# A change to a kernel

A Trainium2 kernel in raw Bass. Each change is traced through the code before it is run; then its result is given, and at the end why.

## The inputs

From the reference program:

~~~python
D_MODEL = 1024
BATCH = 1
SEQ = 512
DEPTH = 2
DEC_BATCH = 8
DEC_SEQ = 4
PAST_LEN = 1024
PAGE_SIZE = 128
D_MIX = D_MODEL
A_WIDTH = D_MIX // 2
A_HD = 64
A_HEADS = A_WIDTH // A_HD
A_KV = 2
A_G = A_HEADS // A_KV
CMP_BLOCK = 64
TOPK = 16
WINDOW = 512
Q_BLOCK = 64
ROPE_THETA = 10000.0
FORCE = float(A_G + 1)
M_WIDTH = D_MIX - A_WIDTH
M_HEADS = 4
M_DV = M_WIDTH // M_HEADS
M_DK = M_DV // 2
M_CHUNK = 64
D_FF = ((8 * D_MODEL) // 3 + 127) // 128 * 128
CONV_W = 3
EPS = 1e-6
IN_SPLITS = (A_HEADS * A_HD, 2 * A_KV * A_HD, 2 * A_KV * A_HD, 2 * A_KV * A_HD, 3 * A_HEADS,
             M_HEADS * M_DK, M_HEADS * M_DK, M_WIDTH, M_WIDTH, 2 * M_HEADS)
IN_WIDTH = sum(IN_SPLITS)
kernel_name = 'nsa_mlstm_convffn_hybrid_step'
F32 = jnp.float32
~~~

The reference program's inputs, by name, type and shape:

~~~text
x_prompt: float32 [1, 512, 1024]
x_sample: float32 [8, 4, 1024]
cache_cmp_kv: float32 [2, 80, 128, 2, 2, 64]
cache_sel_kv: float32 [2, 80, 128, 2, 2, 64]
cache_win_kv: float32 [2, 8, 512, 2, 2, 64]
state_mlstm_C: float32 [2, 8, 4, 64, 128]
state_mlstm_n: float32 [2, 8, 4, 64]
state_mlstm_m: float32 [2, 8, 4]
state_ffn_conv: float32 [2, 8, 2, 2816]
page_table: int32 [8, 8]
c_prompt: float32 [1, 1024]
c_sample: float32 [8, 1024]
norm1_g: float32 [2, 1024]
norm2_g: float32 [2, 1024]
w_mod: float32 [2, 1024, 6144]
b_mod: float32 [2, 6144]
w_in: float32 [2, 1024, 2848]
b_if: float32 [2, 8]
mlstm_norm_g: float32 [2, 512]
w_out: float32 [2, 1024, 1024]
w_up: float32 [2, 1024, 5632]
w_conv: float32 [2, 3, 2816]
b_conv: float32 [2, 2816]
w_down: float32 [2, 2816, 1024]
final_g: float32 [1024]
~~~

## The kernel

This version passes the check below. Parts that the changes do not touch are left out, as marked.

~~~python
import numpy as np
import concourse.bass as bass
from concourse import mybir
from contextlib import ExitStack
D = 1024
SEQ = 512
DEPTH = 2
NB = 8
NT = 4
PAST = 1024
PAGE = 128
N_PHYS = 80
HD = 64
AH = 8
KV = 2
AG = AH // KV
BLK = 64
WINDOW = 512
MH = 4
DK = 64
DV = 128
FF = 2816
EPS = 1e-6
KC = D // 128
TS = NB * NT
TT = SEQ + TS
HALF = TT // 2
PT_ = SEQ // 128
NPG = PAST // PAGE
NEG = -1e30
C_Q, C_KC, C_KS, C_KW, C_G = 0, 512, 768, 1024, 1280
C_MQ, C_MK, C_MV, C_MO, C_IF = 1304, 1560, 1816, 2332, 2844
IN_W = 2852
VA = DV + 1
IN_PARTS = [[(1024, 280), (2840, 8)]] + [[(c, 256)] for c in (1304, 1560, 512, 768, 0, 256, 1816, 2072, 2328, 2584)]
N_SLAB_IN = len(IN_PARTS)
IN_WIDE = [sum(w for _, w in parts) for parts in IN_PARTS]
I_MK, I_MV, I_MO = 2, 7, 9
# ... lines 39 to 74 left out
    tb, tt = np.arange(TS) // NT, np.arange(TS) % NT
# ... lines 76 to 106 left out
def trunk_program(nc, A, O):
# ... lines 108 to 112 left out
    X = mybir.AxisListType.X
# ... lines 114 to 116 left out
    with ctx:
        def sb(name, shape, dt=F):
            return ctx.enter_context(nc.sbuf_tensor(name, shape, dt))
# ... lines 120 to 128 left out
        at, K = 0, {}
# ... lines 130 to 132 left out
        ident, ones = K["ident"], K["ones"]
        def view(name, pattern, **kw):
            return K[name].rearrange(pattern, **kw)
        cos, sin = view("cos", "p (t d) -> p t d", t=5), view("sin", "p (t d) -> p t d", t=5)
        xT = sb("xT", [128, KC, TT])
        xnT = sb_both("xnT", [128, KC, TT])
        NSLAB = 3
        slab = [sb_both(f"slab{i}", [128, 4096]) for i in range(NSLAB)]
        big = sb_both("big", [128, 12288])
        proj = big[:, 0:PT_ * IN_W].rearrange("p (t n) -> p t n", t=PT_)
# ... lines 143 to 150 left out
        rows_bc = sb("rows_bc", [128, 512 + 8 + 128])
        rstd = sb("rstd", [128, TT])
        gates = sb("gates", [128, PT_, 24])
# ... lines 154 to 159 left out
        ps = [ctx.enter_context(nc.psum_tensor(f"ps{i}", [128, 512], F)) for i in range(8)]
# ... lines 161 to 192 left out
        ifg, lf, Gc = w(5, 8), w(5, MH), w(5, MH)
        ms_, gabs, dg = lf, Gc, sb("last_max_diagonal", [MH, MH])[:, :]
# ... lines 195 to 209 stand in the diff
        Pq = xnT[:, 4:8, 0:SEQ]
        PTc_now = big[:, PT_ * IN_W:PT_ * IN_W + SEQ]
# ... lines 212 to 223 left out
        ROUNDS = [(0, 0, 0), (0, 0, 1), (1, 0, 0), (1, 0, 1), (0, 1, 0), (1, 1, 0)]
        SOFT = [(0, 0), (1, 0), (0, 1), (1, 1)]
# ... lines 226 to 254 left out
        w.at = 2 * TT
# ... lines 256 to 259 left out
        w.at = 6656
        ulrow = w(FF)
        csrow = ulrow
        class Signal:
# ... lines 264 to 266 left out
            def at(self, k, L=0, j=0):
                k = k + self.credit
# ... lines 269 to 275 stand in the diff
        pro_silu, pro_ct = ctx.enter_context(nc.semaphore("c_silu")), ctx.enter_context(nc.semaphore("c_transposed"))
# ... lines 277 to 281 left out
        stored = ctx.enter_context(nc.semaphore("outputs_stored"))
# ... lines 283 to 293 left out
        def slab_loads(stage, i, L, j=0):
            s, m = i % NSLAB, PARTS[stage]
            return L * (16 * dmas[s]) + j * (16 * m) + 16 * (first_dma[stage, s] + m * (i // NSLAB + 1))
        MODS = [(s, 0, c) for s, c in zip((0, 1, 2, 3), range(4))]
        MOD_FIRST = []
        for L in range(DEPTH):
# ... lines 300 to 306 left out
        mod_acc, mod_copy, mod_t, mod_add = (sig("mod_accumulated", len(MODS)), sig("mod_part_copied", len(MODS)),
# ... lines 308 to 314 left out
        bc_in = ctx.enter_context(nc.semaphore("layer_gains_loaded"))
# ... lines 316 to 319 left out
            def at(self, k, L=0):
                return self.whole.at(k + self.before, L if self.L is None else self.L)
# ... lines 322 to 332 left out
        IN_ACT = [(i, t) for i in range(N_SLAB_IN) for t in range(4) if i >= I_MO or (i < I_MV and t % 2 == 0)]
        IN_DVE = [(i, t) for i in range(N_SLAB_IN) for t in range(5) if (i, t) not in IN_ACT]
        in_acc = sig("in_accumulated", N_IN)
        in_act, in_dve, in_ds = sig("in_copied_act", len(IN_ACT)), sig("in_copied_dve", len(IN_DVE)), sig("in_decode_copied", N_SLAB_IN)
# ... lines 337 to 340 left out
        mo_g = sig("output_gates_scaled", 1)
        h_sq = sig("head_squares", MH)
# ... lines 343 to 349 stand in the diff
        cm_pe, cm_dve, cm_exp = sig("cmp_means_scores_probsT", 3), sig("cmp_means_shift_probs_probsT_copied", 4), sig("cmp_exp", 1)
        cm_mean, cm_s, cm_t = [Part(cm_pe, n) for n in range(3)]
        cm_meanc, cm_sub, cm_p, cm_tc = [Part(cm_dve, n) for n in range(4)]
        a_s, a_min, a_exp, a_rden = (sig("attn_scores", 64), sig("attn_min", 64), sig("attn_exp", 64),
# ... lines 354 to 367 left out
        d_max, d_exp = sig("dec_max", 4), sig("dec_exp", 4)
# ... lines 369 to 374 stand in the diff
        win_kept = ctx.enter_context(nc.semaphore("window_rows_and_states_stored"))
# ... lines 376 to 397 left out
        def bc(ap, axis, n):
            a = ap.unsqueeze(axis)
            shape = list(a.shape)
            shape[axis] = n
            return a.to_broadcast(shape)
# ... lines 403 to 413 left out
        def _(sp):
# ... lines 415 to 432 left out
            for L in range(DEPTH):
# ... lines 434 to 444 left out
                def load_in_slab(i):
                    wd, at = IN_WIDE[i], 0
                    dst = raw_in(i).rearrange("p (k n) -> p k n", k=8)
# ... lines 448 to 491 left out
                def up_copies(c, q):
                    dst = slab[(2, 0)[c]][:, :]
                    dst = dst.rearrange("p (k h n) -> p k h n", k=8, h=2)
                    return [(dst[:, :, h, :], wup[L, :, :, h, q]) for h in range(2)]
                def down_copies(row, n):
                    dst = slab[1][:, 0:2 * n * D].rearrange("p (k n) -> p k n", n=D)
# ... lines 498 to 505 left out
        def _(pe):
            mm, tr = nc.tensor.matmul, nc.tensor.transpose
# ... lines 508 to 551 left out
            def mod_turn(g, bank):
                pe.wait_ge(mod_copy.sem, mod_copy.at(g + 1))
                if g:
                    pe.wait_ge(mod_add.sem, mod_add.at(g))
                tr(bank[:, 128:256], modp[g % 2], ident).then_inc(mod_t.sem, 1)
# ... lines 557 to 566 left out
            for L in range(DEPTH):
# ... lines 568 to 588 left out
                def gate_rows():
# ... lines 590 to 592 left out
                    tr(ps[7][0:MH, 0:TS], RT[0:TS, 4, 0, :], idn(TS)).then_inc(gt_dT.sem, 1)
# ... lines 594 to 600 left out
                def head_pair(n):
# ... lines 602 to 608 left out
                    for t in range(PT_):
                        ins = tr(ps[(5, 7)[n % 2]][:, 128 * t:128 * t + 128], proj[:, t, c:c + 128], ident)
                    ins.then_inc(mt_tr.sem, 1)
                def heads_decode():
# ... lines 613 to 621 stand in the diff
                    else:
# ... lines 623 to 633 left out
                    for t in range(3 if i == 0 else 0, 5):
# ... lines 635 to 649 left out
                        if (i, t) in beside:
# ... lines 651 to 662 stand in the diff
                        pe.wait_ge(ml_E.sem, ml_E.at(4 * h, L))
                    mm(ps[0][:, :], view("onehot", "p (h n) -> p h n", h=MH)[0:MH, h, :], Grow, start=True, stop=True).then_inc(ml_g.sem, 1)
                    g0 = MOD_FIRST[L] + 2 * h
                    for i in range(PT_):
                        n = 128 * (PT_ - i)
                        if h * 4 + i >= 2:
                            pe.wait_ge(ml_W.sem, ml_W.at(h * 4 + i - 1, L))
# ... lines 670 to 680 stand in the diff
                        pe.wait_ge(ml_Cc.sem, ml_Cc.at(h, L))
                    wo = [0, 512, 896, 1152]
                    va = C_MV + VA * h
                    for t in range(PT_):
                        o_ = ps[3][:, VA * t:VA * t + VA] if t < 3 else ps[4][:, 0:VA]
                        for i in range(t + 1):
                            mm(o_, W[:, wo[i] + 128 * (t - i):wo[i] + 128 * (t - i) + 128], proj[:, i, va:va + VA],
                               start=i == 0, stop=i == t)
                    for i in range(PT_):
# ... lines 690 to 734 stand in the diff
                        u = 2 * s + k
                        pe.wait_ge(a_w.sem, a_w.at(u + 1, L))
                        if s:
                            copied = (a_tca, a_tcd)[k]
                            pe.wait_ge(copied.sem, copied.at(s, L))
# ... lines 740 to 742 left out
                def values(n):
                    g, br = n // 2, n % 2
                    pe.wait_ge(a_tca.sem, a_tca.at(4 * n + 4, L))
                    pe.wait_ge(a_tcd.sem, a_tcd.at(4 * n + 4, L))
                    if n == 0:
                        pe.wait_ge(cm_sub.sem, cm_sub.at(1, L))
# ... lines 749 to 757 left out
                    if br == 1:
                        if g == 0:
# ... lines 760 to 771 stand in the diff
                            ins = tr(ps[7][0:64, 128 * t:128 * t + 128], cS[:, 64 * t:64 * t + 64], ident)
# ... lines 773 to 776 left out
                    if g < MOD_FIRST[L + 1]:
                        if s in (5, 9, 13, 17):
                            if g == MOD_FIRST[L] + 8:
                                pe.wait_ge(cm_tc.sem, cm_tc.at(1, L))
                            pe.wait_ge(mod_add.sem, mod_add.at(g))
# ... lines 782 to 785 left out
                pe.drain().then_inc(stage_done, 1)
                pe.wait_ge(stage_done, stage_end(8, L))
# ... lines 788 to 827 left out
                def turn_keys(r, b):
                    j, br, half = ROUNDS[r]
# ... lines 830 to 834 left out
                    if e >= 2:
                        copied = (d_kta, d_ktd)[b % 2]
                        pe.wait_ge(copied.sem, copied.at(e // 2, L))
                    if r == 5 and b < 2:
                        copied = (d_pta, d_ptd)[b]
# ... lines 840 to 843 left out
                def score(r):
                    j, br, half = ROUNDS[r]
# ... lines 846 to 855 left out
                def turn_probs(u):
                    j, br = SOFT[u]
# ... lines 858 to 877 left out
                def values_of(u):
                    j, br = SOFT[u]
# ... lines 880 to 1103 left out
        def _(act):
# ... lines 1105 to 1117 left out
            def modulated(m, hi, hi_s, shift, between=None):
# ... lines 1119 to 1124 left out
                A_(fr(hi_s), xnT[:, :, SEQ:TT], ACT.Copy).then_inc(x_hi.sem, 1)
# ... lines 1126 to 1133 left out
            def mod_out(g, bank):
                act.wait_ge(mod_acc.sem, mod_acc.at(g + 1))
                A_(modp[g % 2], bank[:, 0:128], ACT.Copy).then_inc(mod_copy.sem, 1)
            def split_in(i, L):
# ... lines 1138 to 1140 left out
                A_(fr(hiW[i % 2][:, 0:8 * IN_WIDE[i]]), raw_in(i), ACT.Copy).then_inc(i_hi.sem, 1)
# ... lines 1142 to 1144 left out
            for L in range(DEPTH):
# ... lines 1146 to 1151 left out
                def gate_exps():
# ... lines 1153 to 1155 left out
                    A_(RT[0:TS, 4, 3, :], RT[0:TS, 4, 3, :], ACT.Exp)
                def heads(n):
                    act.wait_ge(mt_tr.sem, mt_tr.at(n + 1, L))
                    if n < 4:
# ... lines 1160 to 1165 stand in the diff
                    f_, kw_ = (ACT.Sigmoid, {}) if i >= I_MO else (ACT.Copy, {"scale": DK ** -0.5} if i == I_MK else {})
                    if i == 1:
                        gate_log()
                    for t in range(PT_):
# ... lines 1170 to 1173 left out
                        for d, p_ in in_copies(i, proj[:, t, :], ps[n % 4][:, :]):
                            ins = A_(d, p_, f_, **kw_)
# ... lines 1176 to 1181 stand in the diff
                        ins = A_(d, p_, ACT.Copy, **kw_)
                    ins.then_inc(in_ds.sem, 1)
# ... lines 1184 to 1187 left out
                    if i == 6:
                        act.wait_ge(in_dve.sem, in_dve.at(IN_DVE.index((0, 4)) + 1, L))
# ... lines 1190 to 1192 left out
                act.wait_ge(in_dve.sem, in_dve.at(len(IN_DVE), L))
                drain()
                A_(proj_s[:, C_MO:C_MO + 512], proj_s[:, C_MO:C_MO + 512], ACT.Sigmoid)
# ... lines 1196 to 1203 stand in the diff
                        ins = A_(hsq, proj[:, t, C_MV + VA * h:C_MV + VA * h + DV], ACT.Square,
                                 accum_out=hvar[:, 4 * h + t:4 * h + t + 1])
                        drain()
                    ins.then_inc(h_sq.sem, 1)
                wo = [0, 512, 896, 1152]
                for h in range(MH):
# ... lines 1210 to 1217 left out
                    if h == 0:
                        act.wait_ge(d_cmt.sem, d_cmt.at(1, L))
                        kt = ps[7][:, 0:128].rearrange("p (l b h n) -> p l b h n", l=4, h=2, n=2)
# ... lines 1221 to 1246 stand in the diff
                        u = 2 * s + k
                        act.wait_ge(a_min.sem, a_min.at(u + 1, L))
# ... lines 1249 to 1252 left out
                def turned(s):
# ... lines 1254 to 1257 left out
                    A_(probs_at(n, 0, t), ps[4][:, 0:128 * t + 128].rearrange("p (i q) -> p i q", q=128),
                       ACT.Copy).then_inc(a_tca.sem, 1)
                def group_out(g):
                    act.wait_ge(a_o.sem, a_o.at(g + 1, L))
# ... lines 1262 to 1267 stand in the diff
                        exp(s + 2)
                    if s % 8 == 1 and s >= 9:
# ... lines 1270 to 1274 left out
                act.drain().then_inc(stage_done, 1)
                act.wait_ge(stage_done, stage_end(8, L))
                for n in range(4):
                    act.wait_ge(mx_t.sem, mx_t.at(n + 1, L))
                    A_(xnT[:, 4 + n, 0:SEQ], ps[n][:, :], ACT.Copy).then_inc(mx_c.sem, 1)
                def keys_out(r, b):
                    act.wait_ge(d_kt.sem, d_kt.at(4 * r + b + 1, L))
                    A_(KT[:, r % 2, b, :], ps[0][:, :], ACT.Copy).then_inc(d_kta.sem, 1)
                def exp(u):
                    act.wait_ge(d_max.sem, d_max.at(u + 1, L))
                    S_ = scores_at(*SOFT[u])
                    A_(S_, S_, ACT.Exp, bias=small[:, 8 + u:9 + u], accum_out=small[:, 12 + u:13 + u]).then_inc(d_exp.sem, 1)
                def probs_out(u):
# ... lines 1288 to 1291 left out
                    A_(PTs[0:TS, 8, :], ps[7][0:TS, 128:256], ACT.Copy).then_inc(d_pta.sem, 1)
                act.wait_ge(ms_E.sem, ms_E.at(1, L))
                A_(Es, Es, ACT.Exp, bias=Rst[:, 0:1]).then_inc(ms_W.sem, 1)
# ... lines 1295 to 1301 left out
                A_(PTd[:, :, :].rearrange("p j n -> p (j n)"), ps[5][:, 0:256], ACT.Copy).then_inc(d_ctc.sem, 1)
# ... lines 1303 to 1337 left out
                def split_w(q, cd, wait=True):
                    src = slab[(2, 0)[q % 4 // 2]][:, :].rearrange("p (k h n) -> p k h n", k=8, h=2)
# ... lines 1340 to 1403 left out
        def _(dve):
# ... lines 1405 to 1452 left out
            def mod_sum(g, bank):
                _, l_, c = MODS[g]
                dve.wait_ge(mod_t.sem, mod_t.at(g + 1))
                tt(modT[:, 4 * c:4 * c + 4, :], bank[:, 128:256].rearrange("p (q r) -> p q r", q=4)[:, :, 0:9],
                   bc(colsA[:, 48 * l_ + 4 * c:48 * l_ + 4 * c + 4], 2, 9), ALU.add).then_inc(mod_add.sem, 1)
# ... lines 1458 to 1473 left out
            for L in range(DEPTH):
# ... lines 1475 to 1552 left out
                def rotations(i):
                    if i in (3, 4, 5, 7, 8):
                        dve.wait_ge(in_act.sem, in_act.at(IN_ACT.index((min(i, 6), 2)) + 1, L))
# ... lines 1556 to 1560 left out
                    if i == 5:
                        dve.drain().then_inc(roped.sem, 1)
                    if i in (7, 8):
# ... lines 1564 to 1570 stand in the diff
                    if i == 1:
                        gate_log()
                    for t in range(PT_):
                        if (i, t) in IN_DVE:
# ... lines 1575 to 1578 left out
                            ins.then_inc(in_dve.sem, 1)
                        if (i, t) == (1, 3):
                            gate_difference()
                        if (i, t) == (2, 1):
# ... lines 1583 to 1588 stand in the diff
                        ins = stt(d, p_, DK ** -0.5, d, ALU.mult, ALU.add) if i == I_MK else tt(d, d, p_, ALU.add)
                    ins.then_inc(in_dve.sem, 1)
# ... lines 1591 to 1601 stand in the diff
                    for i in range(PT_):
                        ins = tt(E[:, wo[i]:wo[i] + 128], ps[0][:, 128 * i:128 * i + 128], K["causalT"], ALU.add)
# ... lines 1604 to 1606 left out
                    for i in range(PT_):
                        n = 128 * (PT_ - i)
                        dve.wait_ge(ml_qk.sem, ml_qk.at(4 * h + i + 1, L))
# ... lines 1610 to 1615 stand in the diff
                    n3 = ps[3][:, 0:3 * VA].rearrange("p (t d) -> p t d", d=VA)
                    stt(hden[:, 0:3], n3[:, :, DV], -1.0, RT[:, 0:3, 2, h], ALU.mult, ALU.max)
                    stt(hden[:, 3:4], ps[4][:, DV:VA], -1.0, RT[:, 3, 2, h:h + 1], ALU.mult, ALU.max)
                    drain()
                    tt(hden[:, 0:3], hden[:, 0:3], n3[:, :, DV], ALU.max)
                    tt(hden[:, 3:4], hden[:, 3:4], ps[4][:, DV:VA], ALU.max)
                    drain()
                    V.reciprocal(hden, hden)
                    drain()
# ... lines 1625 to 1683 stand in the diff
                        u = 2 * s + k
                        x = ps[2 * (s % 2) + k][:, 0:nk]
                        dve.wait_ge(a_s.sem, a_s.at(u + 1, L))
                        V.tensor_tensor_reduce(x, x, K["later"][:, SEQ - nk:SEQ], 1.0, 3.0e38, ALU.add, ALU.min,
                                               nmin[:, u:u + 1]).then_inc(a_min.sem, 1)
                def inverse(s):
                    dve.wait_ge(a_exp.sem, a_exp.at(2 * s + 2, L))
                    V.reciprocal(rden[:, 2 * s:2 * s + 2], den[:, 2 * s:2 * s + 2]).then_inc(a_rden.sem, 1)
                def turned(s):
# ... lines 1693 to 1695 left out
                        dve.wait_ge(a_pv.sem, a_pv.at(n - 1, L))
# ... lines 1697 to 1710 stand in the diff
                    g = MOD_FIRST[L] + 8 + (s - 8) // 4
                    if s in (8, 12, 16, 20) and g < MOD_FIRST[L + 1]:
                        mod_sum(g, ps[7])
                dve.drain().then_inc(stage_done, 1)
                dve.wait_ge(stage_done, stage_end(8, L))
# ... lines 1716 to 1722 left out
                for k in range(KV):
                    h_ = slice(64 * k, 64 * k + 64)
# ... lines 1725 to 1740 left out
                red(small[:, 0:2], ps[7][:, 0:32].rearrange("p (j n) -> p j n", j=2), X, ALU.max, negate=True).then_inc(d_csub.sem, 1)
# ... lines 1742 to 1748 left out
                def scores_out(r):
                    j, br, half = ROUNDS[r]
# ... lines 1751 to 1808 left out
                for s_ in range(2):
                    h_ = slice(64 * s_, 64 * s_ + 64)
# ... lines 1811 to 1830 left out
                for s_ in range(2):
                    h_ = slice(64 * s_, 64 * s_ + 64)
# ... lines 1833 to 1908 left out
                def split_w(q, cd):
                    src = slab[(2, 0)[q % 4 // 2]][:, :].rearrange("p (k h n) -> p k h n", k=8, h=2)
# ... lines 1911 to 2005 left out
        def _(pool):
# ... lines 2007 to 2012 left out
            for dst, src in ((rowsA[0:96, :], r8(A["b_mod"])), (rowsA[96:112, :], r8(A["norm1_g"])), (rowsA[112:128, :], r8(A["norm2_g"])),
# ... lines 2014 to 2017 left out
                pool.dma_start(dst, src).then_inc(rows_in, 16)
            def load_gains(L):
                for dst, src in ((rows_bc[:, 0:512], A["mlstm_norm_g"][L, :].partition_broadcast(128)),
                                 (rows_bc[:, 512:520], A["b_if"][L, :].partition_broadcast(128)),
                                 (m0s[:, :], A["state_mlstm_m"][L, :, :].rearrange("b h -> h b"))):
                    pool.dma_start(dst, src, allow_slow_non_contiguous=True).then_inc(bc_in, 16)
            load_gains(0)
            n_st = [0]
            def decode_scaled(m, shift):
                pool.wait_ge(n_act.sem, in_norm(n_act, m, KC + 2))
                pool.wait_ge(n_dve.sem, in_norm(n_dve, m, 3))
                d, x_, G_ = xnT[:, :, SEQ:TT], xT[:, :, SEQ:TT], nc.gpsimd.tensor_tensor
                d4 = d.rearrange("p k (b t) -> p k b t", b=NB)
                G_(d, x_, bc(rd, 1, KC), ALU.mult)
                pool.drain()
# ... lines 2033 to 2039 stand in the diff
                    n_st[0] += 16
                    return pool.dma_start(dst, src).then_inc(stored, 16)
                def all_stored():
                    pool.wait_ge(stored, L * ST_ALL + n_st[0])
# ... lines 2044 to 2048 left out
                pool.wait_ge(roped.sem, roped.at(1, L))
                for o_p, o_s, c in ((p_cmp, s_cmp, C_KC), (p_sel, s_sel, C_KS), (p_win, s_win, C_KW)):
                    put(o_p[L].rearrange("o (t p) a k d -> p (o t) (a k d)", p=128), proj[:, :, c:c + 256])
                    if c == C_KW:
                        for b in range(NB):
# ... lines 2054 to 2061 stand in the diff
                pool.wait_ge(ml_Cc.sem, ml_Cc.at(MH, L))
# ... lines 2063 to 2071 stand in the diff
                    g, br, t = s // 8, s // 4 % 2, s % 4
                    nk = 128 * t + 128
                    pool.wait_ge(a_rden.sem, a_rden.at(s + 1, L))
                    for k in range(KV):
# ... lines 2076 to 2079 left out
                pool.drain().then_inc(stage_done, 1)
                pool.wait_ge(stage_done, stage_end(8, L))
# ... lines 2082 to 2086 left out
                for h in range(MH):
                    pool.dma_start(gst[32 * h:32 * h + 32, :],
                                   A["mlstm_norm_g"][L, DV * h:DV * h + DV].partition_broadcast(32)).then_inc(gst_in, 16)
# ... lines 2090 to 2132 left out
            for n in range(10):
                t, hf = n // 2, n % 2
                pool.wait_ge(final_copy.sem, final_copy.at(n + 1))
                dst = y_p[0, 128 * t:128 * t + 128, 512 * hf:512 * hf + 512] if t < 4 else \
# ... lines 2137 to 2165 left out
~~~

## The check

Each version is built for the chip and then run in the instruction-level simulator with its race detector on. The run must end, and the outputs must be finite and agree with the reference within bounds. A version can fail by a data race, a semaphore race, a deadlock, NaN or inf, wrong values, a read of memory that it has not written, or a refusal by the build. The simulator fills memory that was never written with NaN and refuses most reads of bytes that still belong to an earlier tile. The race detector takes semaphore waits and drains, with what follows from them, as order. Queue order serves between TensorE's matmuls and transposes, except in the row-tile case below; on another engine it does not order a compute instruction's write after an earlier compute instruction's read, whatever the distance. It also counts as data races, when nothing orders them, two engines on one PSUM bank and 32-partition quadrant, reads included; two matmuls from different row tiles of one tiling mode into one bank and quadrant; and two Pool instructions in which different Q7 cores both read or both write the same 16 partitions, the cores being counted from each operand's start partition. A wait on an engine's compute instruction covers its earlier compute instructions. Most reads of SBUF or PSUM bytes last written under another tensor's name are refused, padding included.

## Change 1, to the kernel above

~~~diff
--- before.py
+++ after.py
@@ -195,15 +195,17 @@
         w = carve(work)
         kw = w(PT_, MH * DK)
         E, W = w(1280), w(1280)
+        w.at = 8704
         Cp = w(MH, VA)
         hden, hvar, hsq = w(4), w(16), w(128)
         G_s = sb("g_decode", [MH, 3, TS])
         m0s = sb("m0s", [MH, NB])
         mqks = sb("mqks", [128, 4, TS])
         w = carve(work)
-        qT, ksT, kwT = w(AG, SEQ), w(SEQ), w(SEQ)
         PT = w(2, KV, 13 * 128)
-        VmBD, cS = w(512), w(256)
+        assert w.at <= 6656
+        HEADS = [C_KS, C_KW] + [C_Q + 128 * g for g in range(AG)]
+        VmBD, cS = xnT[:, 3, 0:512], big[:, PT_ * IN_W + SEQ:PT_ * IN_W + SEQ + 256]
         w = carve(rstd)
         KmBD, sm = w(16), w(96)
         nmin, den, rden = w(64), w(64), w(64)
@@ -269,7 +271,7 @@
                 assert not isinstance(k, int) or k >= 1, self.name
                 return L * (self.per_iter * self.trips) + j * self.per_iter + k
         sig = Signal
-        FENCES = (5, 6, 8, 12)
+        FENCES = (8, 12)
         stage_done = ctx.enter_context(nc.semaphore("stage_done"))
         def stage_end(n, L):
             return L * (4 * len(FENCES)) + 4 * (FENCES.index(n) + 1)
@@ -343,7 +345,7 @@
         ml_g, ml_qk = sig("neg_g_spread", MH), sig("mlstm_qk", MH * 4)
         ml_diag, ml_E, ml_W = sig("mlstm_diag_masked", MH), sig("mlstm_decay_ready", MH * 4), sig("mlstm_w_ready", MH * 4)
         ml_num, ml_numc = sig("mlstm_num", MH), sig("mlstm_num_copied", MH)
-        ml_kw, roped = sig("mlstm_kw_ready", 1), sig("roped", 1)
+        ml_kw, roped = sig("mlstm_kw_ready", 1), sig("keys_and_queries_roped", 2)
         h_var, h_root = sig("head_var", 1), sig("head_sqrt", 1)
         ml_Cc = sig("mlstm_state_copied", MH)
         th_tr, th_act, th_dve = sig("heads_transposed", 6), sig("heads_copied_act", 3), sig("heads_copied_dve", 3)
@@ -369,6 +371,8 @@
         d_pt, d_pta, d_ptd, d_pv = (sig("dec_probs_transposed", 4), sig("dec_probsT_copied_act", 4),
                                     sig("dec_probsT_copied_dve", 2), sig("dec_pv", 4))
         d_cmb, d_out = sig("dec_combined", 2), sig("dec_out", 1)
+        KEYS_STORED = 16 * (1 + NB + 2 + 2 + 1 + NB)
+        ST_ALL = 16 * (3 + 2 + NB + 1 + NB + 2 + 16 + 8 + 2)
         st_in = ctx.enter_context(nc.semaphore("decode_state_loaded"))
         sn_in = ctx.enter_context(nc.semaphore("decode_n_rows_loaded"))
         gst_in = ctx.enter_context(nc.semaphore("decode_norm_gain_loaded"))
@@ -613,9 +617,19 @@
                     for n in range(4):
                         ins = tr(ps[4][:, TS * n:TS * n + TS], proj_s[:, C_MQ + 128 * n:C_MQ + 128 * n + 128], idn(TS))
                     ins.then_inc(mt_tr.sem, 1)
+                def turn_head(m):
+                    pe.wait_ge(roped.sem, roped.at(1 if m < 2 else 2, L))
+                    if m >= 3:
+                        copied = (th_act, th_dve)[(m - 3) % 2]
+                        pe.wait_ge(copied.sem, copied.at((m - 3) // 2 + 1, L))
+                    for t in range(PT_):
+                        ins = tr(ps[(4, 5, 7)[m % 3]][:, 128 * t:128 * t + 128], proj[:, t, HEADS[m]:HEADS[m] + 128], ident)
+                    ins.then_inc(th_tr.sem, 1)
                 beside = {(1, 2): gate_sums, (2, 0): gate_rows, (2, 2): gate_columns, (3, 0): lambda: head_pair(0),
                           (3, 2): lambda: head_pair(1), (4, 0): lambda: head_pair(2), (4, 2): lambda: head_pair(3),
-                          (5, 0): heads_decode}
+                          (5, 0): heads_decode, (9, 0): lambda: turn_head(0), (9, 2): lambda: turn_head(1),
+                          (10, 0): lambda: turn_head(2), (10, 1): lambda: turn_head(3), (10, 2): lambda: turn_head(4),
+                          (10, 3): lambda: turn_head(5)}
                 for i, cw in enumerate(IN_WIDE):
                     if i == 0:
                         pe.wait_ge(i_lo0.sem, i_lo0.at(4, L))
@@ -651,12 +665,39 @@
                             beside[i, t]()
                     if i >= 3:
                         block_means(i - 3)
-                pe.drain().then_inc(stage_done, 1)
+                pe.drain()
                 pe.sem_inc(slab_out[1], 1)
                 pe.sem_inc(slab_out[2], 1)
-                pe.wait_ge(stage_done, stage_end(5, L))
+                pe.wait_ge(in_act.sem, in_act.at(len(IN_ACT), L))
+                pe.wait_ge(in_dve.sem, in_dve.at(len(IN_DVE), L))
+                def cmp_means():
+                    for t in range(PT_):
+                        mm(ps[5][:, 0:8], proj[:, t, C_KC:C_KC + 128], K["ind8"][:, 8 - 2 * t:16 - 2 * t], start=t == 0,
+                           stop=t == PT_ - 1)
+                    for t in range(PT_):
+                        ins = mm(ps[5][0:64, 8:136], K["ind8"][:, 8 - 2 * t:72 - 2 * t], proj[:, t, C_KC + 128:C_KC + 256],
+                                 start=t == 0, stop=t == PT_ - 1)
+                    ins.then_inc(cm_mean.sem, 1)
+                def cmp_scores():
+                    pe.wait_ge(cm_meanc.sem, cm_meanc.at(1, L))
+                    pe.wait_ge(th_act.sem, th_act.at(3, L))
+                    pe.wait_ge(th_dve.sem, th_dve.at(3, L))
+                    for t in range(PT_):
+                        for g in range(AG):
+                            ins = mm(ps[7][:, 64 * t + 16 * g:64 * t + 16 * g + 16], proj[:, t, 128 * g:128 * g + 128],
+                                     KmBD[:, :], start=True, stop=True)
+                    ins.then_inc(cm_s.sem, 1)
+                def scores(s):
+                    g, br, t = s // 8, s // 4 % 2, s % 4
+                    nk = 128 * t + 128
+                    c = (C_KS, C_KW)[br]
+                    for k in range(KV):
+                        h_ = slice(64 * k, 64 * k + 64)
+                        mm(ps[2 * (s % 2) + k][:, 0:nk], proj[h_, t, 128 * g:128 * g + 128], proj[h_, 0:t + 1, c:c + 128],
+                           start=True, stop=True).then_inc(a_s.sem, 1)
                 pe.wait_ge(d_cmc.sem, d_cmc.at(1, L))
                 tr(ps[7][:, 0:128], Kmd[:, :], ident).then_inc(d_cmt.sem, 1)
+                cmp_means()
                 for h in range(MH):
                     hp, q_ = slice(64 * (h % 2), 64 * (h % 2) + 64), h // 2
                     if h:
@@ -670,11 +711,14 @@
                         ins = mm(ps[1 + i % 2][:, 0:n], mqk[hp, 2 + q_, 128 * i:128 * i + 128], mqk[hp, q_, 128 * i:SEQ],
                                  start=True, stop=True)
                         ins.then_inc(ml_qk.sem, 1)
+                    if h == 1:
+                        pe.wait_ge(cm_sub.sem, cm_sub.at(1, L))
                     if h:
                         mod_turn(g0 - 2, ps[7])
                         mod_part(g0 - 1, ps[6])
                     if h == 0:
                         pe.wait_ge(ml_kw.sem, ml_kw.at(1, L))
+                        pe.wait_ge(cm_meanc.sem, cm_meanc.at(1, L))
                     pe.wait_ge(ml_W.sem, ml_W.at(4 * h + 4, L))
                     if h:
                         pe.wait_ge(ml_numc.sem, ml_numc.at(h, L))
@@ -690,45 +734,19 @@
                         ins = mm(ps[5][0:64, 0:VA], kw[:, i, DK * h:DK * h + DK], proj[:, i, va:va + VA],
                                  start=i == 0, stop=i == PT_ - 1)
                     ins.then_inc(ml_num.sem, 1)
+                    if h == MH - 1:
+                        scores(0)
                     if h:
                         mod_turn(g0 - 1, ps[7])
                     else:
                         pe.wait_ge(ml_Cc.sem, ml_Cc.at(1, L))
+                        cmp_scores()
                     mod_part(g0, ps[6])
+                pe.wait_ge(ml_numc.sem, ml_numc.at(MH, L))
+                scores(1)
                 mod_turn(g0, ps[7])
                 mod_part(g0 + 1, ps[6])
-                mod_turn(g0 + 1, ps[7])
-                pe.drain().then_inc(stage_done, 1)
-                pe.wait_ge(stage_done, stage_end(6, L))
-                for n in range(6):
-                    if n >= 4:
-                        copied = th_act if n % 2 == 0 else th_dve
-                        pe.wait_ge(copied.sem, copied.at((n - 4) // 2 + 1, L))
-                    for t in range(PT_):
-                        c = C_Q + 128 * n if n < 4 else (C_KS, C_KW)[n % 2]
-                        ins = tr(ps[n % 4][:, 128 * t:128 * t + 128], proj[:, t, c:c + 128], ident)
-                    ins.then_inc(th_tr.sem, 1)
-                for t in range(PT_):
-                    mm(ps[4][:, 0:8], proj[:, t, C_KC:C_KC + 128], K["ind8"][:, 8 - 2 * t:16 - 2 * t], start=t == 0, stop=t == PT_ - 1)
-                for t in range(PT_):
-                    ins = mm(ps[5][0:64, 0:128], K["ind8"][:, 8 - 2 * t:72 - 2 * t], proj[:, t, C_KC + 128:C_KC + 256],
-                             start=t == 0, stop=t == PT_ - 1)
-                ins.then_inc(cm_mean.sem, 1)
-                pe.wait_ge(cm_meanc.sem, cm_meanc.at(1, L))
-                pe.wait_ge(th_act.sem, th_act.at(3, L))
-                pe.wait_ge(th_dve.sem, th_dve.at(3, L))
-                for t in range(PT_):
-                    for g in range(AG):
-                        ins = mm(ps[6][:, 64 * t + 16 * g:64 * t + 16 * g + 16], qT[:, g, 128 * t:128 * t + 128],
-                                 KmBD[:, :], start=True, stop=True)
-                ins.then_inc(cm_s.sem, 1)
-                def scores(s):
-                    g, br, t = s // 8, s // 4 % 2, s % 4
-                    nk = 128 * t + 128
-                    for k in range(KV):
-                        h_ = slice(64 * k, 64 * k + 64)
-                        mm(ps[2 * (s % 2) + k][:, 0:nk], qT[h_, g, 128 * t:128 * t + 128], (ksT, kwT)[br][h_, 0:nk],
-                           start=True, stop=True).then_inc(a_s.sem, 1)
+                pe.wait_ge(ml_Cc.sem, ml_Cc.at(MH, L))
                 def turn(s):
                     t = s % 4
                     for k in range(KV):
@@ -760,12 +778,14 @@
                             pe.wait_ge(cm_tc.sem, cm_tc.at(1, L))
                         mm(ps[6][:, :], VmBD[0:64, 128 * g:128 * g + 128], PTc_now[0:64, :], start=False, stop=True,
                            skip_group_check=True).then_inc(a_o.sem, 1)
-                scores(0)
-                scores(1)
                 for s in range(32):
                     turn(s)
                     if s + 2 < 32:
                         scores(s + 2)
+                    if s == 1:
+                        mod_turn(g0 + 1, ps[7])
+                    if s == 3:
+                        pe.wait_ge(mod_add.sem, mod_add.at(g0 + 2))
                     if s == 3:
                         pe.wait_ge(cm_p.sem, cm_p.at(1, L))
                         for t in range(PT_):
@@ -1160,6 +1180,12 @@
                         A_(mqk[:, n, :], ps[(5, 7)[n % 2]][:, :], ACT.Copy).then_inc(mt_cp.sem, 1)
                     else:
                         A_(mqks[:, :, :].rearrange("p n t -> p (n t)"), ps[4][:, 0:128], ACT.Copy).then_inc(mt_cp.sem, 1)
+                def head_turned(m):
+                    act.wait_ge(th_tr.sem, th_tr.at(m + 1, L))
+                    if m == 0:
+                        act.wait_ge(stored, L * ST_ALL + KEYS_STORED)
+                    A_(proj[:, :, HEADS[m]:HEADS[m] + 128], ps[(4, 5, 7)[m % 3]][:, :].rearrange("p (t n) -> p t n", t=PT_), ACT.Copy,
+                       scale=-HD ** -0.5 if m >= 2 else 1.0).then_inc(th_act.sem, 1)
                 for i, cw in enumerate(IN_WIDE):
                     if i + 1 < N_SLAB_IN:
                         split_in(i + 1, L)
@@ -1176,6 +1202,8 @@
                         ins.then_inc(in_act.sem, 1)
                         if i in (3, 4) and t in (0, 2):
                             heads(2 * (i - 3) + t // 2)
+                        if (i, t) in ((9, 1), (10, 1), (10, 3)):
+                            head_turned((0, 2, 4)[((9, 1), (10, 1), (10, 3)).index((i, t))])
                     n = 5 * i + 4
                     act.wait_ge(in_acc.sem, in_acc.at(n + 1, L))
                     for d, p_ in in_copies(i, proj_s[:, :], ps[n % 4][0:TS, :]):
@@ -1196,8 +1224,7 @@
                 act.wait_ge(d_cm.sem, d_cm.at(NB, L))
                 A_(Kmd[:, :], ps[6][:, 0:128], ACT.Copy).then_inc(d_cmc.sem, 1)
                 A_(Vmd[:, :], ps[6][:, 128:256], ACT.Copy)
-                act.drain().then_inc(stage_done, 1)
-                act.wait_ge(stage_done, stage_end(5, L))
+                drain()
                 def squares(h):
                     act.wait_ge(ml_numc.sem, ml_numc.at(h + 1, L))
                     for t in range(PT_):
@@ -1221,26 +1248,17 @@
                         to = KmTd[:, :, :].rearrange("p b (h l n) -> p l b h n", h=2, l=4)
                         for l_ in range(4):
                             A_(to[:, l_, :, :, :], kt[:, l_, :, :, :], ACT.Copy)
+                    if h == 2:
+                        act.wait_ge(cm_sub.sem, cm_sub.at(1, L))
+                        A_(cS, cS, ACT.Exp).then_inc(cm_exp.sem, 1)
                     g0 = MOD_FIRST[L] + 2 * h
                     if h:
                         mod_out(g0 - 1, ps[6])
                     act.wait_ge(ml_num.sem, ml_num.at(h + 1, L))
                     A_(Cp[0:64, h, :], ps[5][0:64, 0:VA], ACT.Copy).then_inc(ml_Cc.sem, 1)
-                    mod_out(g0, ps[6])
                     if h:
                         squares(h - 1)
-                squares(MH - 1)
-                mod_out(g0 + 1, ps[6])
-                act.wait_ge(h_var.sem, h_var.at(1, L))
-                A_(hvar, hvar, ACT.Sqrt).then_inc(h_root.sem, 1)
-                act.drain().then_inc(stage_done, 1)
-                act.wait_ge(stage_done, stage_end(6, L))
-                for n in range(0, 6, 2):
-                    act.wait_ge(th_tr.sem, th_tr.at(n + 1, L))
-                    dst, scale = (qT[:, n, :], -HD ** -0.5) if n < 4 else (ksT[:, :], 1.0)
-                    A_(dst, ps[n % 4][:, :], ACT.Copy, scale=scale).then_inc(th_act.sem, 1)
-                act.wait_ge(cm_sub.sem, cm_sub.at(1, L))
-                A_(cS, cS, ACT.Exp).then_inc(cm_exp.sem, 1)
+                    mod_out(g0, ps[6])
                 def exp(s):
                     nk = 128 * (s % 4) + 128
                     for k in range(KV):
@@ -1262,6 +1280,10 @@
                     A_(xnT[:, g, 0:SEQ], ps[6][:, :], ACT.Copy).then_inc(a_oc.sem, 1)
                 exp(0)
                 exp(1)
+                squares(MH - 1)
+                mod_out(g0 + 1, ps[6])
+                act.wait_ge(h_var.sem, h_var.at(1, L))
+                A_(hvar, hvar, ACT.Sqrt).then_inc(h_root.sem, 1)
                 for s in range(32):
                     turned(s)
                     if s + 2 < 32:
@@ -1564,7 +1586,15 @@
                         for t in (2 * (i - 7), 2 * (i - 7) + 1):
                             rope_prompt(C_Q, 8, t, t + 1)
                     if i == 8:
+                        dve.drain().then_inc(roped.sem, 1)
                         rope_decode(C_Q, 8)
+                def head_turned(m):
+                    dve.wait_ge(th_tr.sem, th_tr.at(m + 1, L))
+                    if m == 1:
+                        dve.wait_ge(stored, L * ST_ALL + KEYS_STORED)
+                    dst, src = proj[:, :, HEADS[m]:HEADS[m] + 128], ps[(4, 5, 7)[m % 3]][:, :].rearrange("p (t n) -> p t n", t=PT_)
+                    ins = ts_(dst, src, -HD ** -0.5, None, ALU.mult) if m >= 2 else cp(dst, src)
+                    ins.then_inc(th_dve.sem, 1)
                 for i, cw in enumerate(IN_WIDE):
                     if i + 1 < N_SLAB_IN:
                         low_in(i + 1)
@@ -1583,6 +1613,10 @@
                             gate_max()
                         if (i, t) == (2, 3):
                             gate_exponents()
+                        if (i, t) in ((9, 3), (10, 2)):
+                            head_turned(1 if i == 9 else 3)
+                    if i == 10:
+                        head_turned(5)
                     n = 5 * i + 4
                     dve.wait_ge(in_ds.sem, in_ds.at(i + 1, L))
                     for d, p_ in in_copies(i, proj_s[:, :], ps[n % 4][TS:2 * TS, :]):
@@ -1591,11 +1625,46 @@
                     if i == 0:
                         gate_inputs()
                     rotations(i)
-                dve.drain().then_inc(stage_done, 1)
-                dve.wait_ge(stage_done, stage_end(5, L))
+                drain()
                 tt(kw[:, :, :].rearrange("p t (h d) -> p t h d", h=MH),
                              proj[:, :, C_MK:C_MK + 256].rearrange("p t (h d) -> p t h d", h=MH),
                              bc(RT[:, 0:4, 1, :], 3, DK), ALU.mult).then_inc(ml_kw.sem, 1)
+                V.memset(KmBD[:, :], 0.0)
+                c4 = cS.rearrange("p (t h n) -> p t h n", t=PT_, h=AH)
+                smv = sm[:, 0:32].rearrange("p (t h) -> p t h", t=PT_)
+                def cmp_means():
+                    dve.wait_ge(cm_mean.sem, cm_mean.at(1, L))
+                    drain()
+                    for k in range(KV):
+                        h_ = slice(64 * k, 64 * k + 64)
+                        cp(KmBD[h_, 8 * k:8 * k + 8], ps[5][h_, 0:8])
+                    vr = bc(ps[5][0:64, 8:136].rearrange("p (k d) -> p k d", k=KV), 1, AG)
+                    tt(VmBD[0:64, :].rearrange("p (g k d) -> p g k d", k=KV, g=AG), vr,
+                       bc(K["hmask"][0:64, :].rearrange("p (g k) -> p g k", k=KV), 3, HD), ALU.mult).then_inc(cm_meanc.sem, 1)
+                def cmp_shift():
+                    dve.wait_ge(cm_s.sem, cm_s.at(1, L))
+                    tt(c4, bc(view("cmpadd", "p (t n) -> p t n", t=PT_), 2, AH),
+                       ps[7][:, 0:256].rearrange("p (t h n) -> p t h n", t=PT_, h=AH), ALU.subtract)
+                    drain()
+                    red(smv, c4, X, ALU.max)
+                    drain()
+                    tt(c4, c4, bc(smv, 3, 8), ALU.subtract).then_inc(cm_sub.sem, 1)
+                def cmp_probs():
+                    dve.wait_ge(cm_exp.sem, cm_exp.at(1, L))
+                    tt(c4, c4, bc(view("cmp01", "p (t n) -> p t n", t=PT_), 2, AH), ALU.mult)
+                    drain()
+                    red(smv, c4, X, ALU.add)
+                    drain()
+                    ts_(sm[:, 32:64], sm[:, 0:32], 0.5, None, ALU.max)
+                    drain()
+                    V.reciprocal(sm[:, 64:96], sm[:, 32:64])
+                    drain()
+                    gv = gates[:, :, :].rearrange("p t (k g b) -> p t g k b", b=3, k=KV)
+                    smg = sm[:, 0:32].rearrange("p (t g k) -> p t g k", t=PT_, g=AG)
+                    tt(smg, sm[:, 64:96].rearrange("p (t g k) -> p t g k", t=PT_, g=AG), gv[:, :, :, :, 0], ALU.mult)
+                    drain()
+                    tt(c4, c4, bc(smv, 3, 8), ALU.mult).then_inc(cm_p.sem, 1)
+                cmp_means()
                 wo = [0, 512, 896, 1152]
                 for h in range(MH):
                     dve.wait_ge(ml_g.sem, ml_g.at(h + 1, L))
@@ -1610,6 +1679,8 @@
                         dve.wait_ge(ml_E.sem, ml_E.at(4 * h + i + 1, L))
                         tt(W[:, wo[i]:wo[i] + n], E[:, wo[i]:wo[i] + n], ps[1 + i % 2][:, 0:n], ALU.mult).then_inc(ml_W.sem, 1)
                     g0 = MOD_FIRST[L] + 2 * h
+                    if h == 2:
+                        cmp_probs()
                     if h:
                         mod_sum(g0 - 2, ps[7])
                     dve.wait_ge(ml_num.sem, ml_num.at(h + 1, L))
@@ -1625,59 +1696,15 @@
                     va = C_MV + VA * h
                     tt(proj[:, 0:3, va:va + DV], n3[:, :, 0:DV], bc(hden[:, 0:3], 2, DV), ALU.mult)
                     ts_(proj[:, 3, va:va + DV], ps[4][:, 0:DV], hden[:, 3:4], None, ALU.mult).then_inc(ml_numc.sem, 1)
-                    if h:
+                    if h == 0:
+                        cmp_shift()
+                    else:
                         mod_sum(g0 - 1, ps[7])
-                Hv = proj[:, :, C_MV:C_MV + MH * VA].rearrange("p t (h d) -> p t h d", d=VA)[:, :, :, 0:DV]
-                Mo = proj[:, :, C_MO:C_MO + 512].rearrange("p t (h d) -> p t h d", h=MH)
-                dve.wait_ge(mo_g.sem, mo_g.at(1, L))
-                dve.wait_ge(h_sq.sem, h_sq.at(MH, L))
-                ts_(hvar, hvar, 1.0 / DV, EPS, ALU.mult, ALU.add).then_inc(h_var.sem, 1)
-                dve.wait_ge(h_root.sem, h_root.at(1, L))
-                V.reciprocal(hvar, hvar)
-                drain()
-                mod_sum(g0, ps[7])
-                tt(Hv, Hv, bc(hvar.rearrange("p (h t) -> p t h", t=PT_), 3, DV), ALU.mult)
-                drain()
-                tt(Mo, Mo, Hv, ALU.mult)
-                mod_sum(g0 + 1, ps[7])
-                dve.drain().then_inc(stage_done, 1)
-                dve.wait_ge(stage_done, stage_end(6, L))
-                V.memset(KmBD[:, :], 0.0)
-                for n in range(1, 6, 2):
-                    dve.wait_ge(th_tr.sem, th_tr.at(n + 1, L))
-                    dst, scale = (qT[:, n, :], -HD ** -0.5) if n < 4 else (kwT[:, :], 1.0)
-                    ts_(dst, ps[n % 4][:, :], scale, None, ALU.mult).then_inc(th_dve.sem, 1)
-                dve.wait_ge(cm_mean.sem, cm_mean.at(1, L))
-                for k in range(KV):
-                    h_ = slice(64 * k, 64 * k + 64)
-                    cp(KmBD[h_, 8 * k:8 * k + 8], ps[4][h_, 0:8])
-                vr = bc(ps[5][0:64, 0:128].rearrange("p (k d) -> p k d", k=KV), 1, AG)
-                tt(VmBD[0:64, :].rearrange("p (g k d) -> p g k d", k=KV, g=AG), vr,
-                                bc(K["hmask"][0:64, :].rearrange("p (g k) -> p g k", k=KV), 3, HD), ALU.mult).then_inc(cm_meanc.sem, 1)
-                dve.wait_ge(cm_s.sem, cm_s.at(1, L))
-                c4 = cS.rearrange("p (t h n) -> p t h n", t=PT_, h=AH)
-                smv = sm[:, 0:32].rearrange("p (t h) -> p t h", t=PT_)
-                tt(c4, bc(view("cmpadd", "p (t n) -> p t n", t=PT_), 2, AH),
-                   ps[6][:, 0:256].rearrange("p (t h n) -> p t h n", t=PT_, h=AH), ALU.subtract)
-                drain()
-                red(smv, c4, X, ALU.max)
-                drain()
-                tt(c4, c4, bc(smv, 3, 8), ALU.subtract).then_inc(cm_sub.sem, 1)
-                def cmp_probs():
-                    dve.wait_ge(cm_exp.sem, cm_exp.at(1, L))
-                    tt(c4, c4, bc(view("cmp01", "p (t n) -> p t n", t=PT_), 2, AH), ALU.mult)
-                    drain()
-                    red(smv, c4, X, ALU.add)
-                    drain()
-                    ts_(sm[:, 32:64], sm[:, 0:32], 0.5, None, ALU.max)
-                    drain()
-                    V.reciprocal(sm[:, 64:96], sm[:, 32:64])
-                    drain()
-                    gv = gates[:, :, :].rearrange("p t (k g b) -> p t g k b", b=3, k=KV)
-                    smg = sm[:, 0:32].rearrange("p (t g k) -> p t g k", t=PT_, g=AG)
-                    tt(smg, sm[:, 64:96].rearrange("p (t g k) -> p t g k", t=PT_, g=AG), gv[:, :, :, :, 0], ALU.mult)
-                    drain()
-                    tt(c4, c4, bc(smv, 3, 8), ALU.mult).then_inc(cm_p.sem, 1)
+                def head_gated(n):
+                    t, h = n // MH, n % MH
+                    va, mo = C_MV + VA * h, C_MO + DV * h
+                    stt(proj[:, t, mo:mo + DV], proj[:, t, va:va + DV], hvar[:, 4 * h + t:4 * h + t + 1], proj[:, t, mo:mo + DV],
+                        ALU.mult, ALU.mult)
                 def lowest(s):
                     nk = 128 * (s % 4) + 128
                     for k in range(KV):
@@ -1697,14 +1724,24 @@
                     cp(probs_at(n, 1, t), ps[5][:, 0:128 * t + 128].rearrange("p (i q) -> p i q", q=128)).then_inc(a_tcd.sem, 1)
                 lowest(0)
                 lowest(1)
+                mod_sum(g0, ps[7])
+                dve.wait_ge(h_sq.sem, h_sq.at(MH, L))
+                ts_(hvar, hvar, 1.0 / DV, EPS, ALU.mult, ALU.add).then_inc(h_var.sem, 1)
                 inverse(0)
-                cmp_probs()
                 for s in range(32):
                     if s + 1 < 32:
                         inverse(s + 1)
                     turned(s)
                     if s + 2 < 32:
                         lowest(s + 2)
+                    if s == 2:
+                        mod_sum(g0 + 1, ps[7])
+                        dve.wait_ge(h_root.sem, h_root.at(1, L))
+                        V.reciprocal(hvar, hvar)
+                        dve.wait_ge(mo_g.sem, mo_g.at(1, L))
+                        drain()
+                    if 9 <= s < 25:
+                        head_gated(s - 9)
                     if s == 3:
                         dve.wait_ge(cm_t.sem, cm_t.at(1, L))
                         cp(PTc_now[0:64, :], ps[7][0:64, :]).then_inc(cm_tc.sem, 1)
@@ -2033,7 +2070,6 @@
                 G_(d4, d4, bc(scale_n[:, :, 1:9], 3, NT), ALU.mult)
                 pool.drain()
                 G_(d4, d4, bc(modT[:, shift:shift + KC, 1:9], 3, NT), ALU.add).then_inc(n_pool.sem, 1)
-            ST_ALL = 16 * (3 + 2 + NB + 1 + NB + 2 + 16 + 8 + 2)
             for L in range(DEPTH):
                 n_st[0] = 0
                 def put(dst, src):
@@ -2054,8 +2090,8 @@
                             put(o_s[L][b, WINDOW - NT:WINDOW].rearrange("t a k d -> t (a k d)"), proj_s[NT * b:NT * b + NT, c:c + 256])
                     else:
                         put(o_s[L].rearrange("b t a k d -> (b t) (a k d)"), proj_s[:, c:c + 256])
-                pool.drain().then_inc(stage_done, 1)
-                pool.wait_ge(stage_done, stage_end(5, L))
+                assert n_st[0] == KEYS_STORED
+                pool.wait_ge(in_act.sem, in_act.at(len(IN_ACT), L))
                 Mo = proj[:, :, C_MO:C_MO + 512]
                 pool.wait_ge(bc_in, 48 * (L + 1))
                 nc.gpsimd.tensor_tensor(Mo, Mo, bc(rows_bc[:, 0:512], 1, PT_), ALU.mult).then_inc(mo_g.sem, 1)
@@ -2063,9 +2099,6 @@
                 put(p_C[L].rearrange("o h k v -> k (o h) v"), Cp[0:64, :, 0:DV])
                 pool.dma_start(p_n[L].rearrange("o h k -> k (o h)"), Cp[0:64, :, DV], allow_slow_non_contiguous=True).then_inc(stored, 16)
                 n_st[0] += 16
-                all_stored()
-                pool.drain().then_inc(stage_done, 1)
-                pool.wait_ge(stage_done, stage_end(6, L))
                 if L + 1 < DEPTH:
                     load_gains(L + 1)
                 for s in range(32):
~~~

### Trace

1. Hunks in order.
- 195: `Cp`, `hden`, `hvar`, `hsq` move to `work` offset 8704. `qT`, `ksT`, `kwT` go. `VmBD` moves to `xnT[:, 3]`, `cS` to the tail of `big`.
- 269: `FENCES` loses 5 and 6.
- 343: `roped` counts 2 per layer.
- 369: `KEYS_STORED`, and `ST_ALL` hoisted.
- 613: `turn_head` in banks 4, 5, 7.
- 651 to 760 (PE): fence 5 becomes waits on `in_act`, `in_dve`; `cmp_means` in ps[5], `cmp_scores` in ps[7]; `scores` reads `proj`; fence 6 goes; `mod_turn(g0 + 1)` moves to s == 1.
- 1160 to 1262 (ACT): `head_turned`, cS exp at h == 2, `squares(3)` and the root after `exp(1)`.
- 1564 to 1697 (DVE): second `roped`, `head_turned`, compressed branch inside the head loop, `head_gated`.
- 2033 to 2063 (Pool): assert, wait on `in_act`; `all_stored()`, drain and fence 6 go before `load_gains(L + 1)`.

2. Space. `kw`, `E`, `W` end at 1024 + 2560 = 3584. PT is 2·2·1664 = 6656, so the assert holds. Cp is 8704 to 9220, and `hsq` ends at 9368, below `ulrow`'s end 6656 + 2816 = 9472. cS is 11920 to 12176 of 12288. Does PT cover Cp during its store? No, 6656 < 8704. Other users of the tail of `big` are left out.

3. In-place turning. `turn_head(m)` uses banks 4,5,7,4,5,7. m = 3 waits for `th_act` 1 (m = 0, bank 4). m = 4 waits for `th_dve` 1 (m = 1, bank 5). m = 5 waits for `th_act` 2 (m = 2, bank 7). ACT copies 0, 2, 4 and DVE copies 1, 3, 5, so the counts match. Could they block? PE (10,1) needs ACT's copy after (9,1); (10,2) needs DVE's after (9,3); (10,3) needs ACT's after (10,1). Each needs only earlier PE turns, so there is no cycle.

4. Do the stores still read natural-order keys? `act.wait_ge(stored, L * ST_ALL + KEYS_STORED)` guards m = 0 and the same DVE wait guards m = 1. The next Pool stores sit behind `ml_Cc.at(MH, L)`, which ACT reaches only after that wait.

5. Values in `scores`. Tile t of `proj[:, t, c:c + 128]` becomes [dim, token], so lhsT `proj[h_, t, 128 * g:...]` is 64 x 128 and rhs `proj[h_, 0:t + 1, c:c + 128]` is 64 x 128(t+1). The scale -HD**-0.5 applies for m >= 2. Shapes and values agree with the old qT/ksT/kwT.

6. Bank 5 and bank 7 after the projections. PE passes `in_dve` complete and `d_cmc`, both after the last head copies, before `cmp_means()`. The head-0 state matmul writes ps[5] after `cm_meanc`. `cmp_scores` writes ps[7] after `ml_Cc.at(1, L)`, which follows ACT's four KmTd copies. `mod_turn` at h == 1 waits for `cm_sub`. The Vmd copy from ps[6] also precedes `ml_Cc` 1, so `mod_part(g0, ps[6])` is ordered.

7. Modulation counts, M = MOD_FIRST[L]. PE parts run M, then M+1, M+2 at h = 1, up to M+6 at h = 3, then M+7. ACT outs are M; M+1, M+2; M+3, M+4; M+5, M+6; then M+7. DVE sums are M, M+1 at h = 1, up to M+5 at h = 3, then M+6, then M+7 at s == 2. PE turns M+7 at s == 1 after scores(3), so DVE's inverse(3) can be met. At s == 3 PE waits for `mod_add.at(g0 + 2)`, which frees banks 6 and 7.

8. Early scores. scores(0) writes banks 0 and 1 after `ml_W.at(16)`, past every E and qk reader. scores(1) writes banks 2 and 3 after `ml_numc.at(MH)`. PT's first writes follow PE turns, which follow the last reads of kw and W. The two row tiles k = 0, 1 use different banks.

9. cS chain: DVE shift at h = 0, ACT exp at h == 2 after `cm_sub`, DVE `cmp_probs` after `cm_exp`. Drains separate the writes of `sm`, and the reuse of `smv` after the shift is ordered through cm_sub and cm_exp. VmBD in `xnT[:, 3]` is overwritten only by group_out(3) after its `a_o`.

10. Norm of heads. hvar is final after `h_sq.at(MH)`, the root, the reciprocal and a drain at s == 2. `head_gated` runs n = 0..15 at s = 9..24 with column 4h + t, the same as `squares` fills. Mo is ready by `mo_g`. The value (V·hvar)·Mo matches the old pair of multiplies.

11. Pool, L = 0, by hand:
- `pool.wait_ge(in_act.sem, ...)` and `pool.wait_ge(bc_in, 48 * (L + 1))`;
- `nc.gpsimd.tensor_tensor(Mo, Mo, bc(rows_bc[:, 0:512], 1, PT_), ALU.mult).then_inc(mo_g.sem, 1)`, which reads rows_bc columns 0 to 511;
- `pool.wait_ge(ml_Cc.sem, ml_Cc.at(MH, L))`, the Cp stores;
- `if L + 1 < DEPTH: load_gains(L + 1)`, whose first DMA writes `rows_bc[:, 0:512]`.
What orders that DMA write after the Pool read of the same bytes? Before, `pool.drain()` and fence 6 stood between. Now neither does.

12. Can another path close it? The read's completion is visible only through `mo_g`. Its shown waiter is DVE at s == 2. Pool's one wait in between is `ml_Cc` 4, incremented by ACT's Cp copy after PE's `ml_num`. In the printed chain behind it, PE waits on in_act, in_dve, d_cmc, ml_E, ml_W, ml_kw, ml_numc, ml_Cc, cm_meanc, cm_sub, th_act, th_dve and the mod signals, and DVE's head loop has no `mo_g` wait. None depends on the gating multiply. The diff hunk ends at the multiply and the `ml_Cc` wait follows directly, so no unseen line lies between.

13. Does Pool's queue serve? The Trainium skill, GPSIMD Engine Reference, says completion gates whatever waits on the instruction's semaphore and does not hold back the next Pool instruction. A DMA's data also moves on separate engines once issued. The check says that off TensorE queue order does not order a compute instruction's write after an earlier compute instruction's read, whatever the distance, and here the write is a DMA's, issued with no wait for the multiply's completion. The intervening wait makes a collision in time unlikely but gives no order. So rows_bc[:, 0:512] has an unordered read and write at L = 0.

14. The rest of `load_gains`: columns 512 to 519 and `m0s` have their DVE gate readers in left-out lines; nothing is concluded there. Cp's store is off PT, and its later `all_stored` is left out.

15. Weighing. Banks, counts, scores and the head gating close in steps 3 to 10. The one open pair is the Pool multiply reading rows_bc against the next layer's gain DMA, present on every schedule since no edge exists. Values would probably still be right, so the race detector should be what reports it, in layer 0.

Verdict before the run: it fails with a data race (chance of passing: 10 in 100).

### Result

The version failed with a data race.

~~~text
RaceCondition: Single-core race (core 0)
WRITE(rows_bc) without proper synchronization with prior op READ(rows_bc) which is Pool instruction #46, but this WRITE is only synchronized with Pool instructions through #23. The current op is SDMA packets on SWDGE queue 0 (qPoolDynamic) engines 0,1,2,3,4,5,6,7,8,9,10,11,12,13,14,15 (#39 on engine 0).
Prior Instruction I-19240 :  PL TensorTensor wait:S[layer_gains_loaded]>=48 out=[dt.float32@big_set+2332:[[12288, 128], [2852, 4], [1, 512]]] in=[dt.float32@big_set+2332:[[12288, 128], [2852, 4], [1, 512]], dt.float32@rows_bc_set:[[648, 128], [0, 4], [1, 512]]] op=AluOpType.mult  update:S[output_gates_scaled]++1
Current Instruction I-19244 :  PL DMACopy out=[dt.float32@rows_bc_set:[[648, 128], [1, 512]]] in=[dt.float32@in_mlstm_norm_g_set+512:[[0, 128], [1, 512]]] queue=qPoolDynamic mode=Copy oob_is_err=True cce_op=AluOpType.bypass single_packet=False ant_dge_precooked=False  update:S[layer_gains_loaded]+=16
~~~

## Trying a fix

Steps 11 to 13 found this fault. Prior instruction #46, I-19240, is the Pool multiply reading rows_bc columns 0 to 511 and incrementing output_gates_scaled; current I-19244 is the first DMA of load_gains(1), ordered only through Pool #23. Removing fence 6 set it off; Pool must wait for mo_g before reloading.

~~~diff
--- before.py
+++ after.py
@@ -2101,4 +2101,5 @@
                 n_st[0] += 16
                 if L + 1 < DEPTH:
+                    pool.wait_ge(mo_g.sem, mo_g.at(1, L))
                     load_gains(L + 1)
                 for s in range(32):
~~~

The new wait counts the multiply's own increment, so all three gain DMAs are issued after its read of rows_bc. The multiply is earlier in Pool's queue and needs nothing later, so no deadlock arises, and no count changes. The remaining risk is hidden: the dropped all_stored() also covered the Cp stores, and left-out lines may reuse offsets 8704 to 9220 or read m0s late. Passing is still the likelier outcome. Chance of passing: 77 in 100.

The patched version passed the check.

The run confirms that waiting for the multiply's own increment closes the reported pair and that no second fault shows; the patched version was not run on a chip. The patch cures the fault and gives up no part of the change. The other two DMAs of `load_gains(L + 1)`, into columns 512 to 519 and `m0s`, are held behind the same wait, though the multiply reads neither. No other printed place needs the same mend.

## Why change 1 failed

The rule that decides: off TensorE, queue order does not order a write, here a DMA's, after an earlier compute instruction's read; the check takes semaphore waits and drains, with what follows from them, as order. Before the change, `pool.drain().then_inc(stage_done, 1)` and the wait for `stage_end(6, L)` gave that order.

By the Trainium skill (GPSIMD Engine Reference), Pool completion gates what waits on its semaphore and does not hold back the next Pool instruction. Pool's wait for `ml_Cc.at(MH, L)` stands in between without waiting for the multiply; whether a chip would read wrong gains was not run and is unclear.

The trace in hindsight. The verdict was right, and so was its guess that the race detector would report the pair in layer 0. Steps 11 and 12 decided it: the first found the multiply and the DMA with the drain gone, the second that `ml_Cc` does not carry the multiply's completion. Both hold.

Step 3's "Each needs only earlier PE turns" is false as written: the copies for m = 0 and m = 1 also wait for Pool's key stores through `stored`, as step 4 quotes, and part of Pool's path to those stores is in left-out lines. The patched run, which ended, shows no deadlock there.

Step 14 left open the readers of columns 512 to 519 and of `m0s`, and the later wait for Cp's store, all in left-out lines. Step 9's "only by group_out(3)" also leans on lines not all printed. The patched version keeps all of these, adds one wait and passed, so the check has no objection to them in that version.

To carry over. When a stage fence is removed, list every buffer that a later DMA or engine write refills, and for each earlier read of it find a drain or a wait that covers that read's completion; for a compute instruction's read, a wait on a later compute instruction of the reading engine covers it too. A wait on a semaphore raised by another engine counts only if the chain behind it includes such a wait or drain.
